# A change to a kernel

A Trainium2 kernel in Tile for eight cores. Each change is traced through the code before it is run; then its result is given, and at the end why.

## The inputs

From the reference program:

~~~python
D_MODEL = 1024
BATCH = 1
SEQ = 1024
DEPTH = 1
D_MIX = D_MODEL
D_CONV = D_MIX // 2
CONV_GROUPS = 8
CONV_GROUP_DIM = D_CONV // CONV_GROUPS
CONV_WIDTH = 3
GDN_HEADS = 4
GDN_HEAD_DIM = (D_MIX - D_CONV) // GDN_HEADS
GDN_WIDTH = GDN_HEADS * GDN_HEAD_DIM
GDN_CONV_WIDTH = 4
GDN_CHUNK = 64
D_FF = 2816
NORM_EPS = 1e-6
D_IN_PROJ = 3 * D_CONV + 4 * GDN_WIDTH + 2 * GDN_HEADS
kernel_name = 'hybrid_conv_gdn_macaron'
_drawn_inputs = setup_float32
def setup_float32(seed: int = 0) -> dict:
    key = jax.random.key(0)
    ks = jax.random.split(key, 20)
    nrm = lambda k_, shape, fan_in: jax.random.normal(k_, shape, jnp.float32) * (fan_in ** -0.5)
    gain = lambda k_, shape: 1.0 + 0.05 * jax.random.normal(k_, shape, jnp.float32)
    L = DEPTH
    return {
        'x': jax.random.normal(ks[0], (BATCH, SEQ, D_MODEL), jnp.float32),
        'ffn1_norm': gain(ks[1], (L, D_MODEL)),
        'ffn1_w_in': nrm(ks[2], (L, D_MODEL, 2 * D_FF), D_MODEL),
        'ffn1_w_out': nrm(ks[3], (L, D_FF, D_MODEL), D_FF),
        'mix_norm': gain(ks[4], (L, D_MODEL)),
        'w_mix_in': nrm(ks[5], (L, D_MODEL, D_IN_PROJ), D_MODEL),
        'conv_short_w': nrm(ks[6], (L, CONV_WIDTH, D_CONV), CONV_WIDTH),
        'conv_out_norm': gain(ks[7], (L, D_CONV)),
        'gdn_conv_w': nrm(ks[8], (L, GDN_CONV_WIDTH, 3 * GDN_WIDTH), GDN_CONV_WIDTH),
        'gdn_A_log': jnp.log(jax.random.uniform(ks[9], (L, GDN_HEADS), jnp.float32, 1.0, 16.0)),
        'gdn_dt_bias': 1.0 + 0.1 * jax.random.normal(ks[10], (L, GDN_HEADS), jnp.float32),
        'gdn_out_norm': gain(ks[11], (L, GDN_HEAD_DIM)),
        'w_mix_out': nrm(ks[12], (L, D_MIX, D_MODEL), D_MIX),
        'ffn2_norm': gain(ks[13], (L, D_MODEL)),
        'ffn2_w_in': nrm(ks[14], (L, D_MODEL, 2 * D_FF), D_MODEL),
        'ffn2_w_out': nrm(ks[15], (L, D_FF, D_MODEL), D_FF),
        'final_norm': gain(ks[16], (D_MODEL,)),
    }
def setup_float32(seed=0):
    import zlib
    import numpy as np
    out = dict(_drawn_inputs(seed))
    spreads = {}
    factors = {'gdn_A_log': 3.363, 'gdn_dt_bias': 8.0, 'gdn_out_norm': 3.82, 'ffn2_norm': 3.404}
    for name, (base, spread) in spreads.items():
        noise = np.random.default_rng([zlib.crc32(name.encode()), seed]).standard_normal(out[name].shape)
        drawn = base * np.exp(spread * noise) if base else spread * noise
        out[name] = __import__('jax').numpy.asarray(drawn.astype(out[name].dtype))
    for name, factor in factors.items():
        out[name] = (out[name] * factor).astype(out[name].dtype)
    return out
def setup_inputs():
    return {k: jnp.asarray(v).astype(jnp.bfloat16) for k, v in setup_float32(0).items()}
~~~

## The kernel

This version passes the check below.

~~~python
import numpy as np
from concourse import mybir, bass
from concourse.masks import make_identity
from concourse.replica_groups import logical_to_physical_core_id, get_dma_mask_from_physical
from concourse.libnrt import PhysicalAddress
BF = mybir.dt.bfloat16
F32 = mybir.dt.float32
AF = mybir.ActivationFunctionType
OP = mybir.AluOpType
G8 = [list(range(8))]
POOL = mybir.EngineType.Pool
D = 1024
KD = 8
FH = 1408
NM = 11
H = 64
HL = 3
TH = H + HL
EPS = 1e-6
BIG = 1e30
def input_shard_spec():
    return {
        "ffn1_w_out": (None, "hbm", None),
        "ffn2_w_out": (None, "hbm", None),
    }
def _tables():
    i = np.arange(128)
    p, f = i[:, None], i[None, :]
    b8, b32, b64 = (p // 8 == f // 8), (p // 32 == f // 32), (p // 64 == f // 64)
    low = f < p
    tabs = [
        low & b8,
        low & b32 & ~b8,
        low & b64 & ~b32,
        (p <= f) & b64,
        np.where(low & b64, 0.0, BIG),
        np.where((p <= f) & b64, 0.0, -BIG),
        b64,
    ]
    return np.concatenate([np.asarray(t, np.float32) for t in tabs], axis=1)
def _peer_of(arm, rank):
    mine = arm.logical % 8
    phys = logical_to_physical_core_id(arm.logical - mine + rank, arm.node_id_4) % 128
    pa = PhysicalAddress.from_phys(phys, node_id=arm.node_id_4)
    return pa, get_dma_mask_from_physical(arm.pa.phys % 128, phys)
def _pair_send(tc, cc, dst, src, sem):
    for arm in tc.SwitchCoreId([POOL], n=128):
        pa, mask = _peer_of(arm, (arm.logical % 8) ^ 1)
        cc.remote_dma(dst, src, remote_sem=sem, pid=pa.pnc, routing_id=pa.rid, dma_engine_mask=mask)
        cc.wait_inc(sem, bin(mask).count("1"), acquire=[dst])
class _Plan:
    def __init__(self):
        self.clk = {"PE": 0.0, "V": 0.0, "S": 0.0}
        self.flags = {}
        self.cur = None
    def issue(self, eng, cols):
        cost = {"PE": max(0.034, cols * 0.00052), "V": 0.07 + cols * 0.00104, "S": 0.07 + cols * 0.00095}[eng]
        c = self.cur
        t = self.clk[eng]
        if c is not None:
            t = max(t, c.dep if eng == "PE" else max(c.dep, c.pe + 0.1), c.last.get(eng, 0.0))
        t += cost
        self.clk[eng] = t
        if c is not None:
            if eng == "PE":
                c.pe = t
            else:
                c.last[eng] = t + 0.1
            c.fin = max(c.fin, t)
    def mark(self, name):
        self.flags[name] = (self.cur.fin if self.cur is not None else 0.0) + 0.12
    def until(self, *names):
        while not all(n in self.flags for n in names):
            yield "blocked"
        if self.cur is not None:
            self.cur.dep = max([self.cur.dep] + [self.flags[n] for n in names])
            yield "dep"
    def run(self, *gens):
        live = [_Stream(g) for g in gens]
        while live:
            now = self.clk["PE"] + 0.05
            order = [s for s in live if s.dep <= now] + sorted((s for s in live if s.dep > now), key=lambda s: s.dep)
            for s in order:
                r = s.step(self)
                if r == "done":
                    live.remove(s)
                if r != "blocked":
                    break
            else:
                raise AssertionError("every stream is blocked")
class _Stream:
    def __init__(self, gen):
        self.gen, self.dep, self.pe, self.fin, self.last = gen, 0.0, 0.0, 0.0, {}
    def step(self, plan):
        plan.cur = self
        self.pe = self.fin = self.dep
        self.last = {}
        try:
            r = next(self.gen)
        except StopIteration:
            r = "done"
        plan.cur = None
        if r is None:
            self.dep = self.fin + 0.12
        elif isinstance(r, float):
            self.dep = self.fin + r
        return r
class _Timed:
    def __init__(self, eng, plan, name):
        self._e, self._p, self._n = eng, plan, name
    def __getattr__(self, attr):
        f = getattr(self._e, attr)
        if not callable(f):
            return f
        def call(*args, **kw):
            o = kw.get("out", args[0] if args else None)
            shape = getattr(o, "shape", None)
            if shape is not None and len(shape) > 1:
                self._p.issue(self._n, int(np.prod([int(v) for v in shape[1:]])))
            return f(*args, **kw)
        return call
def kernel(tc, ins, outs):
    nc = tc.nc
    out = outs[0]
    P, SP = nc.gpsimd, nc.sync
    plan = _Plan()
    V, S, PE = (_Timed(e, plan, n) for e, n in ((nc.vector, "V"), (nc.scalar, "S"), (nc.tensor, "PE")))
    tabs = _tables()
    tab_d = nc.inline_tensor(tabs, name="tabs")
    mk = np.ones((8, 12), np.float32)
    mk[0, 0:3] = 0.0
    mk[1, 6:9] = 0.0
    mask_d = nc.inline_tensor(mk, name="halo_mask")
    pid = nc.partition_id()
    hb_ = pid % 2
    peer = (pid + 9 - 2 * hb_) % 8
    with (
        tc.tile_pool(name="c", bufs=1) as cp,
        tc.tile_pool(name="w", bufs=1) as wp,
        tc.tile_pool(name="t", bufs=1) as tp,
        tc.tile_pool(name="mm", bufs=4, space=bass.MemoryType.PSUM) as pmm,
        tc.tile_pool(name="gd", bufs=1, space=bass.MemoryType.PSUM) as pgd,
    ):
        def mmt(shape, dt=F32):
            return pmm.tile(list(shape), dt, tag="mm", name="mm")
        def view(t, off, shape):
            n = int(np.prod(shape[1:]))
            t = t[:, off:off + n]
            return t.rearrange("p (a b) -> p a b", a=shape[1]) if len(shape) == 3 else t
        def gdt(a, *shapes, dt=F32):
            w = 512 if dt == F32 else 1024
            vs = [view(pgd.tile([128, w], dt, tag=f"gd{a}", name="gd", bufs=2), 0, sh) for sh in shapes]
            return vs if len(vs) > 1 else vs[0]
        two = range(2)
        recv1 = [cp.tile([128, KD, TH], BF, name=f"recv1{i}") for i in two]
        recv2 = [cp.tile([128, KD, H], BF, name=f"recv2{i}") for i in two]
        xx2 = [cp.tile([128, 2, KD, H], BF, name=f"xx2{i}") for i in two]
        recva = [cp.tile([128, 8, 192], BF, name=f"recva{i}") for i in two]
        recvs = [cp.tile([128, 8, 64], BF, name=f"recvs{i}") for i in two]
        ogs = cp.tile([128, 8, 512], BF, name="ogs")
        ogd = nc.dram_tensor("ogd", [8, 128, 512], BF)
        S.preload_act_table_set("natural_log_exp_and_others")
        shared = [recv1[i][:] for i in two] + [recv2[i][:] for i in two] + [xx2[i][:, 1] for i in two]
        shared += [recva[i][:] for i in two] + [recvs[i][:] for i in two] + [ogs[:], ogd[:, :, :]]
        with tc.collective(replica_groups=G8, shared_outs=shared, sems=12) as cc:
            era = tc.tile_pool(name="e1", bufs=1)
            ep = era.__enter__()
            x = ins["x"]
            xo = ep.tile([128, D], BF, name="xo")
            xp = ep.tile([128, D], BF, name="xp")
            xh = ep.tile([12, D], BF, name="xh")
            hm = cp.tile([12, 1], F32, name="hm")
            SP.dma_start(out=xo[0:64, :], in_=x[0, bass.ds(pid * H, H), :])
            SP.dma_start(out=xo[64:128, :], in_=x[0, bass.ds(pid * H + 512, H), :])
            SP.dma_start(out=xp[0:64, :], in_=x[0, bass.ds(peer * H, H), :])
            SP.dma_start(out=xp[64:128, :], in_=x[0, bass.ds(peer * H + 512, H), :])
            for i, c in enumerate((pid, peer)):
                S.dma_start(out=xh[6 * i:6 * i + 3, :], in_=x[0, bass.ds((c * H + (1024 - HL)) % 1024, HL), :])
                S.dma_start(out=xh[6 * i + 3:6 * i + 6, :], in_=x[0, bass.ds(c * H + (512 - HL), HL), :])
            S.dma_start(out=hm[:], in_=mask_d[bass.ds(pid, 1), :].rearrange("a b -> b a"))
            identt = cp.tile([128, 128], BF, name="identt")
            make_identity(nc, identt[:])
            ident = identt[:]
            rows = cp.tile([97, 128], BF, name="rows")
            r0 = 0
            for nm, n in (("ffn1_norm", 8), ("mix_norm", 8), ("ffn2_norm", 8), ("final_norm", 8),
                          ("conv_out_norm", 4), ("gdn_out_norm", 1), ("conv_short_w", 12), ("gdn_conv_w", 48)):
                src = ins[nm]
                while len(src.shape) > 1:
                    src = src[0] if src.shape[0] == 1 else src.flatten()
                P.dma_start(out=rows[r0:r0 + n, :], in_=src.rearrange("(a b) -> a b", b=128))
                r0 += n
            ald = cp.tile([128, 8], BF, name="ald")
            P.dma_start(out=ald[:, 0:4], in_=ins["gdn_A_log"][0:1, :].to_broadcast([128, 4]))
            P.dma_start(out=ald[:, 4:8], in_=ins["gdn_dt_bias"][0:1, :].to_broadcast([128, 4]))
            wba = cp.tile([128, KD, 8], BF, name="wba")
            wmi = ins["w_mix_in"][0].rearrange("(k p) n -> p k n", p=128)
            issued = []
            def ring():
                return wp.tile([128, 4096], BF, name="wblk", tag="wblk", bufs=10)
            def wdma(o, i):
                d = SP.dma_start(out=o, in_=i)
                if len(issued) >= 3:
                    tc.add_manual_dep(d.ins, issued[-3].ins.name,
                                      mybir.DependencyInfo(mybir.DependencyClass.Sync, mybir.DependencyReason.DATA), reason="")
                issued.append(d)
            def load_cols(src, w):
                t = ring()
                views = []
                for c in range(0, w, 256):
                    n = min(256, w - c)
                    v = t[:, c * 8:(c + n) * 8].rearrange("p (k n) -> p k n", k=8)
                    wdma(v, src[:, :, bass.ds(c, n)])
                    views.append(v)
                return lambda m, k: views[m // 2][:, k, (m % 2) * 128:(m % 2) * 128 + 128]
            def load_in(name):
                wi = ins[name + "_w_in"][0].rearrange("(k p) n -> p k n", p=128)
                res = []
                for c0, w in ((0, 512), (512, 512), (1024, 384)):
                    ga = load_cols(wi[:, :, bass.ds(hb_ * FH + c0, w)], w)
                    ua = load_cols(wi[:, :, bass.ds(hb_ * FH + (2816 + c0), w)], w)
                    res.append((ga, ua))
                return res
            def load_rows(src, nk):
                ts = []
                for k0 in range(0, nk, 4):
                    n = min(4, nk - k0)
                    t = ring()[:, 0:n * D].rearrange("p (k n) -> p k n", k=n)
                    for a in range(0, n, 2):
                        b = min(n, a + 2)
                        wdma(t[:, a:b], src[:, k0 + a:k0 + b])
                    ts.append(t)
                return lambda k, d: ts[k // 4][:, k % 4, d * 128:(d + 1) * 128]
            def load_out(name):
                return load_rows(ins[name + "_w_out"][0].rearrange("(m p) n -> p m n", p=128), NM)
            wmix = {}
            def load_mix(nm, c0):
                wmix[nm] = load_cols(wmi[:, :, c0:c0 + 512], 512)
            f1i = load_in("ffn1")
            tabA = ep.tile([128, 384], F32, name="tabA")
            tab = cp.tile([128, 512], F32, name="tab")
            S.dma_start(out=tabA[:], in_=tab_d[:, 0:384])
            S.dma_start(out=tab[:], in_=tab_d[:, 384:896])
            S.dma_start(out=wba[:], in_=wmi[:, :, 3584:3592])
            f1o = load_out("ffn1")
            load_mix("k", 2048)
            load_mix("v", 2560)
            load_mix("q", 1536)
            load_mix("cc", 512)
            load_mix("ch", 1024)
            onesd = cp.tile([128, 128], BF, name="onesd")
            ones1 = cp.tile([128, 128], BF, name="ones1")
            onesq = cp.tile([128, 128], BF, name="onesq")
            onesv = cp.tile([128, 128], BF, name="onesv")
            onesf = cp.tile([128, 128], F32, name="onesf")
            eps1 = cp.tile([128, 1], F32, name="eps1")
            epsq = cp.tile([128, 1], F32, name="epsq")
            V.memset(eps1[:], EPS)
            V.memset(onesd[:], 1.0 / D)
            V.memset(ones1[:], 1.0)
            V.memset(onesq[:], 128.0)
            V.memset(onesv[:], 1.0 / 128)
            V.memset(onesf[:], 1.0)
            V.memset(epsq[:], 128.0 * EPS)
            def rms_pow(out_, in_, eps, scale=1.0):
                n = in_.shape[0]
                S.activation(out_, in_, AF.Ln, bias=(epsq if eps > 2 * EPS else eps1)[:n], scale=scale)
                S.activation(out_, out_, AF.Exp, scale=-0.5)
            def sigmoid(dst, tmp, x):
                S.activation(tmp, x, AF.Exp, scale=-1.0)
                S.activation(tmp, tmp, AF.Ln, bias=1.0)
                S.activation(dst, tmp, AF.Exp, scale=-1.0)
            xnT = ep.tile([128, KD, 4, TH], BF, name="xnT")
            vec = cp.tile([128, 97], F32, name="vec")
            g_f1, g_mx, g_f2, g_fin = (vec[:, i * 8:(i + 1) * 8] for i in range(4))
            g_cv, g_gd = vec[:, 32:36], vec[:, 36:37]
            def x_norm(src, n, nm, eng):
                xn = ep.tile([128, D], BF, name="xn", bufs=3)
                ss = ep.tile([128, 1], F32, name="ss", bufs=3)
                if eng == "s":
                    S.activation(xn[:n], src[:n], AF.Square, accum_out=ss[:n])
                else:
                    V.scalar_tensor_tensor(out=xn[:n], in0=src[:n], scalar=1.0, in1=src[:n], op0=OP.mult, op1=OP.mult,
                                           accum_out=ss[:n])
                rs = ep.tile([128, 1], F32, name="rs", bufs=3)
                rms_pow(rs[:n], ss[:n], EPS, scale=1.0 / D)
                V.tensor_scalar(out=xn[:n], in0=src[:n], scalar1=rs[:n], scalar2=None, op0=OP.mult)
                ps = mmt((128, KD, n), BF)
                for k in range(KD):
                    PE.transpose(ps[:, k, :], xn[:n, k * 128:(k + 1) * 128], ident[:n, :n])
                return ps
            po_ = x_norm(xo, 128, "o", "s")
            vps = gdt(0, (128, 97), dt=BF)
            PE.transpose(vps[:], rows[:], ident[0:97, 0:97])
            V.tensor_copy(vec[:], vps[:])
            g4 = g_f1.unsqueeze(2).unsqueeze(3)
            def x_evac(ps, s):
                V.tensor_tensor(out=xnT[:, :, s:s + 2, HL:], in0=ps[:].rearrange("p k (a b) -> p k a b", a=2),
                                in1=g4.to_broadcast([128, KD, 2, H]), op=OP.mult)
            x_evac(po_, 0)
            V.tensor_scalar(out=xh[:], in0=xh[:], scalar1=hm[:], scalar2=None, op0=OP.mult)
            ph_ = x_norm(xh, 12, "h", "s")
            V.tensor_tensor(out=xnT[:, :, :, 0:HL], in0=ph_[:].rearrange("p k (a b) -> p k a b", a=4),
                            in1=g4.to_broadcast([128, KD, 4, HL]), op=OP.mult)
            x_evac(x_norm(xp, 128, "p", "v"), 2)
            def phase1(pool, fi, n, rhs, h):
                for m in range(NM):
                    ga, ua = fi[m // 4]
                    pg, pu = mmt((128, n)), mmt((128, n))
                    for w, ps in ((ga, pg), (ua, pu)):
                        for k in range(KD):
                            PE.matmul(ps[:], lhsT=w(m % 4, k), rhs=rhs(k), start=k == 0, stop=k == KD - 1)
                    sg = pool.tile([128, n], F32, name="sg", bufs=2)
                    sigmoid(sg[:], sg[:], pg[:])
                    V.tensor_tensor(out=sg[:], in0=pg[:], in1=sg[:], op=OP.mult)
                    V.tensor_tensor(out=h(m), in0=pu[:], in1=sg[:], op=OP.mult)
            def phase2(fo, h, n, sink):
                for dd in range(2):
                    ps = mmt((128, 4, n))
                    for d in range(4):
                        for m in range(NM):
                            PE.matmul(ps[:, d, :], lhsT=fo(m, dd * 4 + d), rhs=h(m), start=m == 0, stop=m == NM - 1)
                    sink(slice(dd * 4, dd * 4 + 4), ps)
            h1 = tp.tile([128, NM, 4 * TH], BF, name="hid", tag="hid", bufs=1)
            phase1(ep, f1i, 4 * TH, lambda k: xnT[:, k, :, :].rearrange("p a b -> p (a b)"), lambda m: h1[:, m, :])
            load_mix("cb", 0)
            load_mix("z", 3072)
            wmo = load_rows(ins["w_mix_out"][0].rearrange("(k p) n -> p k n", p=128), 8)
            tabb = cp.tile([128, 512], BF, name="tabb")
            V.tensor_copy(tabb[:, 0:384], tabA[:])
            V.tensor_copy(tabb[:, 384:512], tab[:, 384:512])
            tb = lambda i: tabb[:, min(i, 3) * 128:min(i, 3) * 128 + 128]
            tf = lambda i: tab[:, (i - 3) * 128:(i - 2) * 128]
            diag = cp.tile([128, 60, 128], BF, name="diag")
            P.tensor_tensor(out=diag[:], in0=ident.unsqueeze(1).to_broadcast([128, 60, 128]),
                            in1=vec[:, 37:97].unsqueeze(2).to_broadcast([128, 60, 128]), op=OP.mult)
            xT = cp.tile([128, KD, 2, TH], BF, name="xT")
            for src, n in ((xo, 128), (xh, 12)):
                ps = mmt((128, KD, n), BF)
                for k in range(KD):
                    PE.transpose(ps[:, k, :], src[:n, k * 128:(k + 1) * 128], ident[:n, :n])
                if n == 128:
                    V.tensor_copy(xT[:, :, :, HL:], ps[:].rearrange("p k (a b) -> p k a b", a=2))
                else:
                    V.tensor_copy(xT[:, :, :, 0:HL], ps[:, :, 0:6].rearrange("p k (a b) -> p k a b", a=2))
            adp = cp.tile([128, 2, 2], F32, name="adp")
            ald4 = ald[:].rearrange("p (c j h) -> p c j h", c=2, j=2)
            V.tensor_copy(adp[0:64], ald4[0:64, :, :, 0])
            V.tensor_copy(adp[64:128], ald4[64:128, :, :, 1])
            ea = cp.tile([128, 2], F32, name="ea")
            S.activation(ea[:], adp[:, 0, :], AF.Exp)
            seg = lambda s: (lambda m: h1[:, m, s * TH:(s + 1) * TH])
            b2 = lambda a, n=128: a.unsqueeze(1).to_broadcast([128, 2, n])
            st = [dict() for _ in two]
            until, mark = plan.until, plan.mark
            def ffn1_peer(a):
                send = tp.tile([128, KD, TH], BF, name="send1", tag="send", bufs=2)
                phase2(f1o, seg(2 + a), TH, lambda sl, ps: S.activation(send[:, sl, :], ps[:], AF.Copy, scale=0.5))
                _pair_send(tc, cc, recv1[a][:], send[:], cc.sems[a])
                xr = tp.tile([128, KD, TH], F32, name="xr", tag="f2k", bufs=3)
                P.tensor_tensor(out=xr[:], in0=recv1[a][:], in1=xT[:, :, a, :], op=OP.add)
                st[a]["xr"] = xr
            def ffn1_own(a):
                q = st[a]
                xr = q["xr"]
                hr = tp.tile([128, KD, TH], F32, name="hr", bufs=2)
                hb = tp.tile([128, KD, TH], BF, name="hb", bufs=2)
                sq = tp.tile([128, KD, TH], BF, name="sq", tag="sq", bufs=2)
                q.update(hr=hr, hb=hb, sq=sq)
                h = seg(a)
                for dd in two:
                    ps = mmt((128, 4, TH))
                    sl = slice(dd * 4, dd * 4 + 4)
                    for d in range(4):
                        for m in range(NM):
                            PE.matmul(ps[:, d, :], lhsT=f1o(m, dd * 4 + d), rhs=h(m), start=m == 0, stop=m == NM - 1)
                        if d < 3:
                            yield "free"
                    V.scalar_tensor_tensor(out=hr[:, sl, :], in0=ps[:], scalar=0.5, in1=xr[:, sl, :], op0=OP.mult, op1=OP.add)
                    S.activation(sq[:, sl, :], hr[:, sl, :], AF.Square)
                    V.tensor_tensor(out=hb[:, sl, :], in0=hr[:, sl, :], in1=g_mx[:, sl].unsqueeze(2).to_broadcast([128, 4, TH]), op=OP.mult)
                    yield "free"
            def rstd(a):
                q = st[a]
                sq, hb = q["sq"], q["hb"]
                ps = mmt((128, 128))
                for k in range(KD):
                    PE.matmul(ps[:, 0:TH], lhsT=onesd[:], rhs=sq[:, k, :], start=k == 0, stop=k == KD - 1)
                for hs in (slice(0, 64), slice(64, 128)):
                    for k in range(KD):
                        PE.matmul(ps[hs, 88:89], lhsT=sq[:, k, HL:], rhs=onesd[:, 0:1], start=k == 0, stop=k == KD - 1)
                    for k in range(KD):
                        PE.matmul(ps[hs, 80:88], lhsT=hb[:, k, HL:], rhs=wba[:, k, :], start=k == 0, stop=k == KD - 1)
                rb = tp.tile([128, TH], F32, name="rb", bufs=2)
                rms_pow(rb[:], ps[:, 0:TH], EPS)
                rt = tp.tile([128, 1], F32, name="rt", bufs=2)
                rms_pow(rt[:], ps[:, 88:89], EPS)
                ba = tp.tile([128, 2, 2], F32, name="ba", bufs=2)
                ps4 = ps[:, 80:88].rearrange("p (c j h) -> p c j h", c=2, j=2)
                V.tensor_scalar(out=ba[0:64], in0=ps4[0:64, :, :, 0], scalar1=rt[0:64], scalar2=None, op0=OP.mult)
                V.tensor_scalar(out=ba[64:128], in0=ps4[64:128, :, :, 1], scalar1=rt[64:128], scalar2=None, op0=OP.mult)
                q["rb"] = rb
                q["ba"] = ba
            def uproj(a, nm):
                hb, rb = st[a]["hb"], st[a]["rb"]
                dst = gp.tile([128, 4, TH], BF, name=f"u{nm}", tag="u", bufs=6)
                ps = mmt((128, 4, TH))
                for j in range(4):
                    for k in range(KD):
                        PE.matmul(ps[:, j, :], lhsT=wmix[nm](j, k), rhs=hb[:, k, :], start=k == 0, stop=k == KD - 1)
                    if j < 3:
                        yield "free"
                V.tensor_tensor(out=dst[:], in0=ps[:], in1=rb[:].unsqueeze(1).to_broadcast([128, 4, TH]), op=OP.mult)
                st[a]["u" + nm] = dst
                mark(f"{nm}{a}")
                yield "free"
            def gate(a):
                q = st[a]
                ba = q["ba"]
                t2 = lambda nm, w=2: gp.tile([128, w], F32, name=nm, bufs=2)
                sp, y, g = t2("sp"), t2("y"), t2("g")
                V.tensor_tensor(out=y[:], in0=ba[:, 1, :], in1=adp[:, 1, :], op=OP.add)
                V.scalar_tensor_tensor(out=sp[:], in0=y[:], scalar=-1.0, in1=y[:], op0=OP.mult, op1=OP.min)
                bexp, beta, nbeta = t2("bexp"), t2("beta"), t2("nbeta")
                S.activation(bexp[:], ba[:, 0, :], AF.Exp, scale=-1.0)
                S.activation(sp[:], sp[:], AF.Exp)
                S.activation(sp[:], sp[:], AF.Ln, bias=1.0)
                yield
                V.tensor_scalar(out=bexp[:], in0=bexp[:], scalar1=1.0, scalar2=None, op0=OP.add)
                V.reciprocal(beta[:], bexp[:])
                V.tensor_scalar(out=nbeta[:], in0=beta[:], scalar1=-1.0, scalar2=None, op0=OP.mult)
                V.scalar_tensor_tensor(out=sp[:], in0=y[:], scalar=0.0, in1=sp[:], op0=OP.max, op1=OP.add)
                V.scalar_tensor_tensor(out=g[:], in0=sp[:], scalar=-1.0, in1=ea[:], op0=OP.mult, op1=OP.mult)
                gm = gp.tile([128, 2, 2], F32, name="gm", bufs=2)
                V.memset(gm[:], 0.0)
                V.tensor_copy(gm[0:64, :, 0], g[0:64, :])
                V.tensor_copy(gm[64:128, :, 1], g[64:128, :])
                elm = gp.tile([128, 2, 2], F32, name="elm", bufs=2)
                V.memset(elm[:], 0.0)
                yield
                rowg = gdt(a, (128, 2, 128))
                gcp = gdt(a, (128, 8))
                PE.matmul(gcp[:, 0:2], lhsT=tf(3), rhs=g[:], start=True, stop=True)
                PE.matmul(gcp[:, 2:4], lhsT=tf(6), rhs=g[:], start=True, stop=True)
                PE.matmul(gcp[:, 4:8], lhsT=onesf[:], rhs=gm[:].rearrange("p a b -> p (a b)"), start=True, stop=True)
                for j in two:
                    PE.matmul(rowg[:, j, :], lhsT=g[:, j:j + 1].to_broadcast([128, 128]), rhs=tf(3), start=True, stop=True)
                gc, ngc = t2("gc", 4), t2("ngc")
                gl = t2("gl", 4)
                V.tensor_copy(gc[:], gcp[:, 0:4])
                S.activation(gl[:], gcp[:, 4:8], AF.Exp)
                eg, bg, el = t2("eg"), t2("bg"), t2("el")
                V.tensor_scalar(out=ngc[:], in0=gc[:, 0:2], scalar1=-1.0, scalar2=None, op0=OP.mult)
                V.tensor_tensor(out=el[:], in0=gc[:, 2:4], in1=gc[:, 0:2], op=OP.subtract)
                d1 = gp.tile([128, 2, 128], F32, name="d1", tag=f"f1k{a}", bufs=3)
                d3 = gp.tile([128, 2, 128], F32, name="d3", tag=f"f1k{a}", bufs=3)
                V.tensor_tensor(out=d1[:], in0=rowg[:], in1=b2(tf(4)), op=OP.add)
                V.tensor_tensor(out=d3[:], in0=rowg[:], in1=b2(tf(5)), op=OP.add)
                erow = gp.tile([128, 2, 128], BF, name="erow", bufs=2)
                S.activation(erow[:], rowg[:], AF.Exp)
                yield
                e1 = gp.tile([128, 2, 128], BF, name="e1", bufs=2)
                e3 = gp.tile([128, 2, 128], BF, name="e3", bufs=2)
                for j in two:
                    S.activation(e1[:, j, :], d1[:, j, :], AF.Exp, scale=-1.0, bias=gc[:, j:j + 1])
                q.update(beta=beta, nbeta=nbeta, e1=e1)
                mark(f"e1{a}")
                yield
                S.activation(eg[:], gc[:, 0:2], AF.Exp)
                S.activation(elm[0:64, :, 0], el[0:64, :], AF.Exp)
                S.activation(elm[64:128, :, 1], el[64:128, :], AF.Exp)
                V.tensor_tensor(out=bg[:], in0=eg[:], in1=beta[:], op=OP.mult)
                yield
                for j in two:
                    S.activation(e3[:, j, :], d3[:, j, :], AF.Exp, bias=ngc[:, j:j + 1])
                q.update(bg=bg, elm=elm, gl=gl, e3=e3, erow=erow)
                mark(f"gate{a}")
            def qkv(a, nm, grp):
                yield from until(f"{nm}{a}")
                u = st[a]["u" + nm]
                ps = mmt((128, 4, H))
                for j in range(4):
                    for tap in range(4):
                        PE.matmul(ps[:, j, :], lhsT=diag[:, 12 + tap * 12 + grp * 4 + j, :], rhs=u[:, j, tap:tap + H],
                                  start=tap == 0, stop=tap == 3)
                s = gp.tile([128, 4, H], BF, name="s_" + nm, tag="s", bufs=5)
                e = gp.tile([128, 4, H], F32, name="se", tag=f"f1k{a}", bufs=3)
                sigmoid(e[:], e[:], ps[:])
                yield
                V.tensor_tensor(out=s[:], in0=ps[:], in1=e[:], op=OP.mult)
                st[a]["s" + nm] = s
                mark(f"s{nm}{a}")
            def l2n(a, nm, ones, eps):
                s = st[a]["s" + nm]
                q2 = gp.tile([128, 4, H], BF, name="q2", tag="tmp", bufs=2)
                V.tensor_tensor(out=q2[:], in0=s[:], in1=s[:], op=OP.mult)
                yield
                ps = mmt((128, 4, H))
                PE.matmul(ps[:], lhsT=ones[:], rhs=q2[:], start=True, stop=True)
                rn = gp.tile([128, 4, H], F32, name="rn", tag=f"f1k{a}", bufs=3)
                rms_pow(rn[:], ps[:], eps)
                yield
                o = gp.tile([128, 2, 128], BF, name="n_" + nm, bufs=2)
                V.tensor_tensor(out=o[:], in0=s[:].rearrange("p (j h) t -> p j (h t)", j=2),
                                in1=rn[:].rearrange("p (j h) t -> p j (h t)", j=2), op=OP.mult)
                st[a]["n" + nm] = o
                yield
            def gdn(a):
                q = st[a]
                m8, m32, m64 = tb(0), tb(1), tb(2)
                yield from qkv(a, "k", 1)
                yield from l2n(a, "k", ones1, EPS)
                kn = q["nk"]
                pk = gdt(a, (128, 2, 128))
                for j in two:
                    PE.matmul(pk[:, j, :], lhsT=kn[:, j, :], rhs=kn[:, j, :], start=True, stop=True)
                yield from until(f"e1{a}")
                ct = lambda nm: gp.tile([128, 2, 128], BF, name=nm, tag=f"ch{a}", bufs=7)
                NL = ct("NL")
                for j in two:
                    V.scalar_tensor_tensor(out=NL[:, j, :], in0=pk[:, j, :], scalar=q["nbeta"][:, j:j + 1], in1=q["e1"][:, j, :],
                                           op0=OP.mult, op1=OP.mult)
                N0 = ct("N0")
                C32 = gp.tile([128, 2, 128], BF, name="C32", bufs=2)
                C64 = gp.tile([128, 2, 128], BF, name="C64", bufs=2)
                V.tensor_tensor(out=N0[:], in0=NL[:], in1=b2(m8), op=OP.mult)
                yield
                tps = gdt(a, (128, 2, 128), dt=BF)
                for j in two:
                    PE.transpose(tps[:, j, :], N0[:, j, :], ident)
                N0T, A0, A0T = ct("N0T"), ct("A0"), ct("A0T")
                S.copy(N0T[:], tps[:])
                V.tensor_tensor(out=A0[:], in0=N0[:], in1=b2(ident), op=OP.add)
                V.tensor_tensor(out=A0T[:], in0=tps[:], in1=b2(ident), op=OP.add)
                V.tensor_tensor(out=C32[:], in0=NL[:], in1=b2(m32), op=OP.mult)
                V.tensor_tensor(out=C64[:], in0=NL[:], in1=b2(m64), op=OP.mult)
                yield
                def chain(*steps):
                    res = []
                    for i, (nm, l, r, add) in enumerate(steps):
                        ps = gdt(a, (128, 2, 128))
                        for j in two:
                            if add is not None and i == 1:
                                PE.matmul(ps[:, j, :], lhsT=ident, rhs=add[:, j, :], start=True, stop=False)
                            PE.matmul(ps[:, j, :], lhsT=l[:, j, :], rhs=r[:, j, :], start=add is None or i == 0, stop=True)
                        o = ct(nm)
                        if i == 1:
                            S.copy(o[:], ps)
                        elif add is not None:
                            V.tensor_tensor(out=o[:], in0=ps, in1=add[:], op=OP.add)
                        else:
                            V.tensor_copy(o[:], ps)
                        res.append(o)
                    return res
                N2T, N2 = chain(("N2T", N0, N0T, None), ("N2", N0T, N0, None))
                yield
                Q1, Q1T = chain(("Q1", N2T, A0, A0), ("Q1T", A0, N2T, A0T))
                N4T, = chain(("N4T", N2, N2T, None))
                yield
                T8T, T8 = chain(("T8T", Q1, N4T, Q1T), ("T8", N4T, Q1, Q1))
                yield
                MT, M = chain(("MT", C32, T8T, None), ("M", T8T, C32, None))
                yield
                Y, YT = chain(("Y", MT, T8, T8), ("YT", T8, MT, T8T))
                M2T, = chain(("M2T", M, MT, None))
                yield
                T32T, = chain(("T32T", Y, M2T, YT))
                yield from until(f"sv{a}", f"gate{a}")
                sv = q["sv"]
                rt_ = lambda nm: gp.tile([128, 2, 256], BF, name=nm, tag=f"r{a}", bufs=3)
                R = rt_("R")
                kps = gdt(a, (128, 2, 128), dt=BF)
                for j in two:
                    PE.transpose(kps[:, j, :], kn[:, j, :], ident)
                kd = gp.tile([128, 2, 2, 128], BF, name="kd", bufs=2)
                for j in two:
                    V.tensor_scalar(out=R[:, j, 128:], in0=kps[:, j, :], scalar1=q["bg"][:, j:j + 1], scalar2=None, op0=OP.mult)
                vps = gdt(a, (128, 2, 128), dt=BF)
                for j in two:
                    PE.transpose(vps[:, j, :], sv[:, 2 * j:2 * j + 2, :].rearrange("p a b -> p (a b)"), ident)
                for j in two:
                    S.activation(R[:, j, 0:128], vps[:, j, :], AF.Copy, scale=q["beta"][:, j:j + 1])
                yield
                for j in two:
                    for hh in two:
                        S.activation(kd[:, j, hh, :], kps[:, j, :], AF.Copy, scale=q["elm"][:, j, hh:hh + 1])
                MFT, = chain(("MFT", C64, T32T, None))
                def rhs_step(nm, l, r, add):
                    o = rt_(nm)
                    for j in two:
                        ps = gdt(a, (128, 256))
                        if add is not None and j == 1:
                            PE.matmul(ps[:], lhsT=ident, rhs=add[:, j, :], start=True, stop=False)
                        PE.matmul(ps[:], lhsT=l[:, j, :], rhs=r[:, j, :], start=add is None or j == 0, stop=True)
                        if j == 1:
                            S.copy(o[:, j, :], ps[:])
                        elif add is not None:
                            V.tensor_tensor(out=o[:, j, :], in0=ps[:], in1=add[:, j, :], op=OP.add)
                        else:
                            V.tensor_copy(o[:, j, :], ps[:])
                    return o
                X0 = rhs_step("X0", T32T, R, None)
                yield
                X = rhs_step("X", MFT, X0, X0)
                q["X"] = X
                mark(f"X{a}")
                yield
                sa = gp.tile([128, 4, 2, 192], BF, name="sa", bufs=1)
                for j in two:
                    pa_, pb_ = gdt(a, (128, 2, 128), (128, 2, 128))
                    PE.matmul(pa_[:], lhsT=X[:, j, 128:], rhs=kd[:, j], start=True, stop=True)
                    for hh in two:
                        PE.matmul(pb_[:, hh, :], lhsT=kd[:, j, hh, :], rhs=X[:, j, 0:128], start=True, stop=True)
                    for hh in two:
                        h = 2 * j + hh
                        V.scalar_tensor_tensor(out=sa[:, h, 0, 0:128], in0=ident, scalar=q["gl"][:, h:h + 1], in1=pa_[:, hh, :],
                                               op0=OP.mult, op1=OP.subtract)
                    S.copy(sa[:, 2 * j:2 * j + 2, :, 128:192], pb_[:].rearrange("p h (a b) -> p h a b", a=2))
                    V.tensor_copy(sa[:, 2 * j:2 * j + 2, 1, 0:128], sa[:, 2 * j:2 * j + 2, 0, 0:128])
                n = cc.remote_dma_broadcast_einops(recva[a][:], sa[:].rearrange("p a b f -> p (a b) f"), remote_sem=cc.sems[2 + a],
                                                   rearrange="R p S f -> S p R f")
                cc.wait_inc(cc.sems[2 + a], n, acquire=[recva[a][:]])
                mark(f"sa{a}")
            def scan(a):
                stt = gp.tile([128, 8, 64], BF, name="stt", bufs=1)
                if a == 0:
                    V.memset(stt[:, 0, :], 0.0)
                    V.tensor_copy(stt[:, 1, :], recva[0][:, 0, 128:192])
                else:
                    V.tensor_copy(stt[:, 0, :], carry[:])
                yield
                for r in range(1 - a, 8 - a):
                    ps = gdt(a, (128, 64))
                    PE.matmul(ps[:], lhsT=recva[a][:, r, 0:128], rhs=stt[:, r, :], start=True, stop=True)
                    V.tensor_tensor(out=stt[:, r + 1, :] if r < 7 else carry[:], in0=ps[:], in1=recva[a][:, r, 128:192], op=OP.add)
                    if r == 6:
                        n = cc.remote_dma_broadcast_einops(recvs[a][:], stt[:], remote_sem=cc.sems[4 + a], rearrange="R p S f -> S p R f")
                        cc.wait_inc(cc.sems[4 + a], n, acquire=[recvs[a][:]])
                    yield
            def attn(a):
                q = st[a]
                yield from qkv(a, "q", 0)
                yield from l2n(a, "q", onesq, 128.0 * EPS)
                kn, qn = q["nk"], q["nq"]
                pq = mmt((128, 2, 128))
                for j in two:
                    PE.matmul(pq[:, j, :], lhsT=kn[:, j, :], rhs=qn[:, j, :], start=True, stop=True)
                atT, qd, qe = (gp.tile([128, 2, 128], BF, name=nm, bufs=2) for nm in ("atT", "qd", "qe"))
                yield from until(f"gate{a}")
                V.tensor_tensor(out=atT[:], in0=pq[:], in1=q["e3"][:], op=OP.mult)
                V.tensor_tensor(out=qd[:], in0=qn[:], in1=q["erow"][:], op=OP.mult)
                yield
                yield from until(f"X{a}")
                X = q["X"]
                pw = mmt((128, 2, 128))
                for j in two:
                    PE.matmul(pw[:, j, :], lhsT=X[:, j, 128:], rhs=atT[:, j, :], start=True, stop=True)
                V.tensor_tensor(out=qe[:], in0=qd[:], in1=pw[:], op=OP.subtract)
                q.update(atT=atT, qe=qe)
                mark(f"attn{a}")
            def short_conv(a):
                q = st[a]
                yT = tp.tile([128, 8, H], BF, name="yT", bufs=2)
                f1 = lambda nm: gp.tile([128, 4, H], F32, name=nm, tag=f"f1k{a}", bufs=3)
                yield from until(f"cc{a}", f"ch{a}")
                V.tensor_tensor(out=q["ucc"][:], in0=q["ucc"][:], in1=q["uch"][:], op=OP.mult)
                yield
                yield from until(f"cb{a}")
                pc = mmt((128, 4, H))
                for j in range(4):
                    for tap in range(3):
                        PE.matmul(pc[:, j, :], lhsT=diag[:, tap * 4 + j, :], rhs=q["ucc"][:, j, 1 + tap:1 + tap + H],
                                  start=tap == 0, stop=tap == 2)
                yc = f1("yc")
                V.tensor_tensor(out=yc[:], in0=pc[:], in1=q["ucb"][:, :, HL:], op=OP.mult)
                yield
                y2 = gp.tile([128, 4, H], BF, name="y2", tag="tmp", bufs=2)
                S.activation(y2[:], yc[:], AF.Square)
                yield
                ps = mmt((128, 4, H))
                PE.matmul(ps[:], lhsT=tb(6), rhs=y2[:], start=True, stop=True)
                rc = f1("rc")
                rms_pow(rc[:], ps[:], EPS, scale=1.0 / 64)
                yield
                V.tensor_tensor(out=rc[:], in0=rc[:], in1=g_cv.unsqueeze(2).to_broadcast([128, 4, H]), op=OP.mult)
                V.tensor_tensor(out=yT[:, 0:4, :], in0=yc[:], in1=rc[:], op=OP.mult)
                q["yT"] = yT
                yield from until(f"z{a}")
                ze = f1("ze")
                sigmoid(ze[:], ze[:], q["uz"][:, :, HL:])
                yield
                zs = gp.tile([128, 4, H], BF, name="zs", bufs=2)
                V.scalar_tensor_tensor(out=zs[:], in0=q["uz"][:, :, HL:], scalar=g_gd, in1=ze[:], op0=OP.mult, op1=OP.mult)
                q["zs"] = zs
                mark(f"conv{a}")
            def mix_out(a):
                q = st[a]
                yield from until(f"conv{a}", f"attn{a}")
                yT, X, atT, qe, zs = (q[n] for n in ("yT", "X", "atT", "qe", "zs"))
                po = gdt(a, (128, 2, 128))
                S4 = recvs[a][:].rearrange("p (h a) f -> p h (a f)", a=2)
                for j in two:
                    PE.matmul(po[:, j, :], lhsT=X[:, j, 0:128], rhs=atT[:, j, :], start=True, stop=False)
                    for hh in two:
                        sl = slice(hh * 64, hh * 64 + 64)
                        PE.matmul(po[:, j, sl], lhsT=S4[:, 2 * j + hh, :], rhs=qe[:, j, sl], start=False, stop=hh == 1)
                o2 = gp.tile([128, 2, 128], BF, name="o2", tag="tmp", bufs=2)
                S.activation(o2[:], po[:], AF.Square)
                f1 = lambda nm: gp.tile([128, 2, 128], F32, name=nm, tag=f"f1k{a}", bufs=3)
                ogt = f1("ogt")
                v4 = lambda t: t[:].rearrange("p (j h) t -> p j (h t)", j=2)
                V.tensor_tensor(out=ogt[:], in0=po[:], in1=v4(zs), op=OP.mult)
                yield
                ps = gdt(a, (128, 2, 128))
                PE.matmul(ps[:], lhsT=onesv[:], rhs=o2[:], start=True, stop=True)
                ro = f1("ro")
                rms_pow(ro[:], ps[:], EPS)
                yield
                V.tensor_tensor(out=yT[:, 4:8, :].rearrange("p (j h) t -> p j (h t)", j=2), in0=ogt[:], in1=ro[:], op=OP.mult)
                yield
                h2 = q["hr"][:, :, HL:]
                sq2 = tp.tile([128, KD, H], BF, name="sq2", tag="sq", bufs=2)
                hg = tp.tile([128, KD, H], F32, name="hg", tag="f2k", bufs=3)
                for dd in two:
                    ps = gdt(a, (128, 4, H))
                    for d in range(4):
                        for k in range(KD):
                            PE.matmul(ps[:, d, :], lhsT=wmo(k, dd * 4 + d), rhs=yT[:, k, :], start=k == 0, stop=k == KD - 1)
                    sl = slice(dd * 4, dd * 4 + 4)
                    V.tensor_tensor(out=h2[:, sl, :], in0=ps[:], in1=h2[:, sl, :], op=OP.add)
                    S.activation(sq2[:, sl, :], h2[:, sl, :], AF.Square)
                    yield
                V.tensor_tensor(out=hg[:], in0=h2, in1=g_f2.unsqueeze(2).to_broadcast([128, KD, H]), op=OP.mult)
                yield from colnorm(a, sq2, hg, xx2[a][:, 0])
                q["h2"] = h2
                _pair_send(tc, cc, xx2[a][:, 1], xx2[a][:, 0], cc.sems[6 + a])
                mark(f"mix{a}")
            def colnorm(a, sqt, hg, dst):
                ps = gdt(a, (128, H))
                for k in range(KD):
                    PE.matmul(ps[:], lhsT=onesd[:], rhs=sqt[:, k, :], start=k == 0, stop=k == KD - 1)
                r = tp.tile([128, H], F32, name="r2", bufs=2)
                rms_pow(r[:], ps[:], EPS)
                yield
                c4 = lambda t: t.rearrange("p (c k) t -> p c k t", c=2)
                if len(dst.shape) == 3:
                    dst = c4(dst)
                V.tensor_tensor(out=dst, in0=c4(hg[:]), in1=r[:].unsqueeze(1).unsqueeze(1).to_broadcast([128, 2, 4, H]), op=OP.mult)
                yield
            def ffn2_in(a):
                if a == 0:
                    st[0]["hid2"] = tp.tile([128, 2, NM, 2, H], BF, name="hid2", tag="hid", bufs=1)
                hid = st[0]["hid2"][:, a]
                for m in range(NM):
                    ga, ua = f2i[m // 4]
                    pg, pu = mmt((128, 2, H)), mmt((128, 2, H))
                    for w, ps in ((ga, pg), (ua, pu)):
                        for k in range(KD):
                            PE.matmul(ps[:], lhsT=w(m % 4, k), rhs=xx2[a][:, :, k, :], start=k == 0, stop=k == KD - 1)
                    sg = tp.tile([128, 2, H], F32, name="sg2", bufs=3)
                    sigmoid(sg[:], sg[:], pg[:])
                    V.tensor_tensor(out=sg[:], in0=pg[:], in1=sg[:], op=OP.mult)
                    V.tensor_tensor(out=hid[:, m], in0=pu[:], in1=sg[:], op=OP.mult)
                    yield "free"
                st[a]["hid"] = hid
            def ffn2_peer(a):
                hid = st[a]["hid"]
                send = tp.tile([128, KD, H], BF, name="send2", tag="send", bufs=2)
                phase2(f2o, lambda m: hid[:, m, 1, :], H, lambda sl, ps: S.activation(send[:, sl, :], ps[:], AF.Copy, scale=0.5))
                _pair_send(tc, cc, recv2[a][:], send[:], cc.sems[8 + a])
                h2r = tp.tile([128, KD, H], F32, name="h2r", tag="f2k", bufs=3)
                P.tensor_tensor(out=h2r[:], in0=recv2[a][:], in1=st[a]["h2"], op=OP.add)
                st[a]["h2r"] = h2r
            def ffn2_own(a):
                hid, h2r = st[a]["hid"], st[a]["h2r"]
                sq3 = tp.tile([128, KD, H], BF, name="sq3", tag="sq", bufs=2)
                def sink(sl, ps):
                    V.scalar_tensor_tensor(out=h2r[:, sl, :], in0=ps[:], scalar=0.5, in1=h2r[:, sl, :], op0=OP.mult, op1=OP.add)
                    S.activation(sq3[:, sl, :], h2r[:, sl, :], AF.Square)
                    V.tensor_tensor(out=h2r[:, sl, :], in0=h2r[:, sl, :], in1=g_fin[:, sl].unsqueeze(2).to_broadcast([128, 4, H]), op=OP.mult)
                phase2(f2o, lambda m: hid[:, m, 0, :], H, sink)
                yield
                oT = tp.tile([128, 4, 2, H], BF, name="oT", bufs=1)
                yield from colnorm(a, sq3, h2r, oT[:].rearrange("p k c t -> p c k t"))
                ps = gdt(a, (128, 4, 128), dt=BF)
                for k in range(4):
                    PE.transpose(ps[:, k, :], oT[:, k].rearrange("p c t -> p (c t)"), ident)
                ot = tp.tile([128, 512], BF, name="ot", bufs=1)
                V.tensor_copy(ot[:].rearrange("p (a b) -> p a b", a=4), ps[:])
                og, pat = (ogd[:, :, :], "R p f -> S R p f") if a == 0 else (ogs[:], "R p f -> S p R f")
                n = cc.remote_dma_broadcast_einops(og, ot[:], remote_sem=cc.sems[10 + a], repeat=pat)
                cc.wait_inc(cc.sems[10 + a], n, acquire=[og])
                mark(f"og{a}")
            def store(a):
                for c in two:
                    ov = out[0, a * 512:(a + 1) * 512, c * 512:(c + 1) * 512]
                    eng = SP if c == 0 else S
                    if a == 0:
                        eng.dma_start(out=ov.rearrange("(r t) f -> r t f", t=H), in_=ogd[:, c * 64:(c + 1) * 64, :])
                    else:
                        eng.dma_start(out=ov.rearrange("(r t) f -> t r f", t=H), in_=ogs[c * 64:(c + 1) * 64])
            def half_stream(a):
                yield from gdn(a)
                yield 3.0
                yield from scan(a)
                yield 2.6
                yield from mix_out(a)
            def fill():
                yield from ffn1_own(1)
                yield from uproj(0, "v")
                rstd(1)
                mark("rstd1")
                yield "free"
                yield from uproj(1, "k")
                mark("kb")
                yield from uproj(0, "q")
                yield from uproj(1, "v")
                yield from uproj(1, "q")
                for a in two:
                    for nm in ("cc", "ch", "cb", "z"):
                        yield from uproj(a, nm)
                yield from until("mix0")
                yield 2.5
                yield from ffn2_in(0)
            def late(a, flag, g_):
                yield from until(flag)
                yield from g_
            era.__exit__(None, None, None)
            gpool = tc.tile_pool(name="g", bufs=1, reuse_waits="tile")
            gp = gpool.__enter__()
            carry = gp.tile([128, 64], BF, name="carry")
            f2i = load_in("ffn2")
            f2o = load_out("ffn2")
            ET = mybir.EngineType
            with tc.manual_schedule(engines={ET.PE, ET.DVE, ET.Activation, ET.Pool}):
                ffn1_peer(0)
                ffn1_peer(1)
                plan.run(ffn1_own(0))
                rstd(0)
                plan.run(uproj(0, "k"))
                plan.run(half_stream(0), gate(0), late(0, "sk0", qkv(0, "v", 2)),
                         late(1, "kb", half_stream(1)), late(1, "rstd1", gate(1)), late(1, "sk1", qkv(1, "v", 2)),
                         late(0, "q0", attn(0)), short_conv(0), late(1, "q1", attn(1)), short_conv(1), fill())
                plan.run(ffn2_in(1))
                ffn2_peer(0)
                ffn2_peer(1)
                plan.run(ffn2_own(0))
                plan.run(ffn2_own(1))
            store(0)
            store(1)
            gpool.__exit__(None, None, None)
~~~

## The check

Each version is built for the chip and then run in the instruction-level simulator with its race detector on. The run must end, and the outputs must be finite and agree with the reference within bounds. A version can fail by a data race, a semaphore race, a deadlock, NaN or inf, wrong values, a read of memory that it has not written, or a refusal by the build. The simulator fills memory that was never written with NaN and refuses most reads of bytes that still belong to an earlier tile. Tile gives a tile its slot at its first write; tiles of one tag take their slots in the order in which the code first writes them, while other ready work may be reordered; a deadlock over slots is found when the kernel is built. The race detector takes semaphore waits and drains, with what follows from them, as order. Queue order serves between TensorE's matmuls and transposes, except in the row-tile case below; on another engine it does not order a compute instruction's write after an earlier compute instruction's read, whatever the distance. It also counts as data races, when nothing orders them, two engines on one PSUM bank and 32-partition quadrant, reads included; two matmuls from different row tiles of one tiling mode into one bank and quadrant; and two Pool instructions in which different Q7 cores both read or both write the same 16 partitions, the cores being counted from each operand's start partition. A wait on an engine's compute instruction covers its earlier compute instructions. Most reads of SBUF or PSUM bytes last written under another tensor's name are refused, padding included.

## Change 1, to the kernel above

~~~diff
--- before.py
+++ after.py
@@ -79,7 +79,10 @@
         live = [_Stream(g) for g in gens]
         while live:
             now = self.clk["PE"] + 0.05
-            order = [s for s in live if s.dep <= now] + sorted((s for s in live if s.dep > now), key=lambda s: s.dep)
+            late = max(self.clk["V"], self.clk["S"]) > now + 1.0
+            ready = [s for s in live if s.dep <= now]
+            order = [s for s in ready if not late or s is live[0] or s.light]
+            order += sorted((s for s in live if s.dep > now), key=lambda s: s.dep) + [s for s in ready if s not in order]
             for s in order:
                 r = s.step(self)
                 if r == "done":
@@ -90,7 +93,7 @@
                 raise AssertionError("every stream is blocked")
 class _Stream:
     def __init__(self, gen):
-        self.gen, self.dep, self.pe, self.fin, self.last = gen, 0.0, 0.0, 0.0, {}
+        self.gen, self.light, self.dep, self.pe, self.fin, self.last = gen, False, 0.0, 0.0, 0.0, {}
     def step(self, plan):
         plan.cur = self
         self.pe = self.fin = self.dep
@@ -100,6 +103,8 @@
         except StopIteration:
             r = "done"
         plan.cur = None
+        if r != "blocked":
+            self.light = r == "free"
         if r is None:
             self.dep = self.fin + 0.12
         elif isinstance(r, float):
~~~

### Trace

1. The diff, hunk by hunk.
 - Hunk 1, `_Plan.run`: adds `late`, true when the modelled V or S clock exceeds `now + 1.0`. When late, ready streams are kept only if they are `live[0]` or `light`. Future streams follow, and held ready streams come last.
 - Hunk 2: `_Stream` gains `light = False`.
 - Hunk 3: `light` becomes `r == "free"` after any non-blocked step.
 - No shape, index, semaphore or operand changes. What changes is the trace order on PE, DVE, Activation and Pool under `tc.manual_schedule`, and with it the slot order of tags such as `f1k{a}`, `gd{a}` and `mm`, and for `u` the place of the readers among the writes.

2. Can the picker run dry? `order` still holds every live stream, because held ones are appended. "every stream is blocked" needs the same true blockage as before. `late` as a local does not collide, since the kernel's `late(...)` lives in another scope.

3. Are values needed by name still traced first?
 - `until` guards `nbeta`, `e1`, `gate`, `sv` and `X`.
 - `q["nk"]` in `attn` and `carry` in `scan(1)` have no flag. `half_stream(0)` is `live[0]`, so half 0 is favoured.
 - `half_stream(1)` precedes `attn(1)` in the list, and `kb` is marked three projections before `q1`.
 - Data order follows from Tile's semaphores, so a new order alone creates no race.

4. Start of the main run, with PE at 0 after `uproj(0,"k")`: V is about 0.45 and S about -1.65.
 - `half_stream(0)` issues qkv at about 0.8. Its three S operations of 0.313 put S at 2.55 with PE at 1.31, so late holds.
 - Fill steps once, then `gate(0)` runs step 2. Fill continues, and gate step 3 comes at about 2.5.

5. Question: can `pk` take a `gd0` slot before `rowg` and `gcp`?
 - `gd{a}` has `bufs=2`. `pk = gdt(a, ...)` is written and then waits at `yield from until(f"e1{a}")`.
 - Gate step 3 takes both slots before it can mark `e1`. If `pk` came first, `rowg` would wait for `pk`'s reader, which waits for `e1`.
 - For half 0, step 3 is traced at about 2.5, while `half_stream(0)` is still between its qkv steps. Order holds there.

6. The same question for half 1.
 - `gate(1)` opens at `rstd1`, near PE 6.3, and `half_stream(1)` at `kb`, near 8.1.
 - Neither is `live[0]`, and both yield `None`, so neither is light. Both advance mainly in non-late windows, where `half_stream(1)` has the earlier list place.
 - Near 6 to 8 the windows go to l2n of half 0, gate step 4 and qkv v, so `gate(1)` is not clearly started before `kb`.
 - A window opens when the lag falls under 1 µs. A just-stepped stream is ready only about 1.1 µs later, so `gate(1)` often gets the next window. But `half_stream(0)` keeps adding V work in its chain, which can postpone windows past that readiness.
 - `half_stream(1)` needs about five steps to `pk`; `gate(1)` needs three to `rowg`. The margin is small and not closed by any `until`.

7. Tag `u`, `bufs=6`, in fill order: k0, v0, k1, q0, v1, q1, then cc0 on k0, ch0 on v0, cb0 on k1, z0 on q0, cc1 on v1, ch1 on q1, cb1 on cc0, z1 on ch0.
 - Before, fill was last in `live`, so every ready consumer was traced ahead of it. Now fill is light and overtakes held consumers.
 - If z0's `V.tensor_tensor(out=dst[:]...)` is traced before `attn(0)`'s qkv matmuls, DVE waits for a later PE instruction. PE may stop earlier on a chain matmul that needs DVE, which closes a cycle.
 - An estimate puts z0 near 18 µs. S has about 10 µs for roughly 9 µs of earlier work, so this is close rather than certain.

8. Tag `f1k{a}`, `bufs=3`: `d3` lives to the last gate step, and `se`, `rn` and `yc` share the tag. Holding the gate stretches `d3`; with `se_v`, `yc` and `rc` four would be wanted. The list order of non-late windows makes this less likely.

9. Weighing: no operand, semaphore or address fault appears. The exposed point is that slot reuse was kept safe by fill's low priority and by the gate keeping pace, and both are now inverted whenever V or S lag. The leading forecast is a build-time slot deadlock, with `gd1` (`pk` against `rowg`) or `u` as the likeliest place. The estimated margins leave a pass nearly as likely.

Verdict before the run: it deadlocks (chance of passing: 45 in 100).

### Result

The version deadlocked.

~~~text
concourse.bass_interp.DeadlockException: Deadlock detected!
Tile uz_2480 (needed by I-2525, InstTensorTensor from kernel.py::125) is waiting for a slot of tag 'u' of pool 'g' (bufs=6); all of that tag's slots are held by ucb_2143, ucb_2429, ucc_2005, ucc_2262, uch_2380, uz_2194.
Tile wblk_620 (needed by I-621, InstDMACopy from kernel.py::207) is waiting for a slot of tag 'wblk' (without tag= or offset=, a tile's tag is its name) of pool 'w' (bufs=10); all of that tag's slots are held by wblk_554, wblk_557, wblk_596, wblk_599, wblk_602, wblk_605, wblk_608, wblk_611, wblk_614, wblk_617.
If the tiles on a line above must be live at the same time, raise bufs= for their tag or give some of them another tag.
Core 0, ins I-2529, InstTensorTensor from kernel.py::125 deadlocked waiting for instruction I-2525, InstTensorTensor from kernel.py::125 to start in instruction I-2529
Core 0, ins I-2538, InstTensorCopy from kernel.py::125 deadlocked waiting for instruction I-2529, InstTensorTensor from kernel.py::125 to start in instruction I-2538
Core 0, ins I-2555, InstMatmult from kernel.py::125 deadlocke
~~~

## Trying a fix

Step 7 found it, one projection early: uz_2480 is z1, not z0. The six holders are cc0, cb0, z0, cc1, ch1 and cb1, so `short_conv(0)` was held back too long. A repair can keep light `fill` from writing a seventh live `u`; counting covers every projection. The message is cut.

~~~diff
--- before.py
+++ after.py
@@ -53,4 +53,5 @@
         self.clk = {"PE": 0.0, "V": 0.0, "S": 0.0}
         self.flags = {}
+        self.held = 0
         self.cur = None
     def issue(self, eng, cols):
@@ -409,4 +410,7 @@
             def uproj(a, nm):
                 hb, rb = st[a]["hb"], st[a]["rb"]
+                while plan.held >= 6:
+                    yield "blocked"
+                plan.held += 1
                 dst = gp.tile([128, 4, TH], BF, name=f"u{nm}", tag="u", bufs=6)
                 ps = mmt((128, 4, TH))
@@ -489,4 +493,5 @@
                         PE.matmul(ps[:, j, :], lhsT=diag[:, 12 + tap * 12 + grp * 4 + j, :], rhs=u[:, j, tap:tap + H],
                                   start=tap == 0, stop=tap == 3)
+                plan.held -= 1
                 s = gp.tile([128, 4, H], BF, name="s_" + nm, tag="s", bufs=5)
                 e = gp.tile([128, 4, H], F32, name="se", tag=f"f1k{a}", bufs=3)
@@ -670,4 +675,5 @@
                 yield from until(f"cc{a}", f"ch{a}")
                 V.tensor_tensor(out=q["ucc"][:], in0=q["ucc"][:], in1=q["uch"][:], op=OP.mult)
+                plan.held -= 1
                 yield
                 yield from until(f"cb{a}")
@@ -679,4 +685,5 @@
                 yc = f1("yc")
                 V.tensor_tensor(out=yc[:], in0=pc[:], in1=q["ucb"][:, :, HL:], op=OP.mult)
+                plan.held -= 2
                 yield
                 y2 = gp.tile([128, 4, H], BF, name="y2", tag="tmp", bufs=2)
@@ -698,4 +705,5 @@
                 V.scalar_tensor_tensor(out=zs[:], in0=q["uz"][:, :, HL:], scalar=g_gd, in1=ze[:], op0=OP.mult, op1=OP.mult)
                 q["zs"] = zs
+                plan.held -= 1
                 mark(f"conv{a}")
             def mix_out(a):
~~~

Each projection now starts only when at most five `u` tiles still lack a traced last reader, so its slot never depends on a later instruction. Every consumer of the six live tiles can advance without the next projection, so the picker cannot run dry. A blocked step keeps `light`. The remaining risk is the altered order after the block, where `f1k{a}` or `gd1` could show a second slot cycle that the first one hid. Chance of passing: 72 in 100.

The patched version passed the check.

The run confirms that counting live `u` tiles cures the deadlock for the check; it was not run on a chip. "one projection early" is false: z0 is the tenth `u` tile and z1 the fourteenth, four later. "Every consumer of the six live tiles can advance without the next projection" is false too: `short_conv(0)` with cc0 live waits for ch0 and then for cb0. At most two of the six tiles can wait so, and the consumers of the others can advance, so the picker still does not run dry. The count is taken before a projection's matmuls, though the slot is taken at its DVE write, so the guard can hold a projection back earlier than its slot requires. `f1k{a}` and `gd{a}` still have no such guard.

## Why change 1 failed

Slots are given in traced order, so before the nth tile of `u` is written, the last readers of n - 6 earlier ones must have run. A reader traced after that write can still run first only if it is on another engine and nothing ahead of it needs the write. For z1 that is eight, and seven were free: the first six and ch0. The eighth is likely cc0, read last by the `pc` matmuls. The message shows I-2529 and I-2538 waiting in turn behind I-2525, the write of z1, and a matmul, I-2555, stopped as well: that fits a PE queue that cannot reach the missing reader. Before the change `fill` stood last in `live`, behind every ready consumer.

On a chip. The build stops while the instructions are being ordered, so no program exists and nothing reaches a chip.

The trace in hindsight. The forecast was right. Step 7 decided it: `fill` overtakes held consumers of tag `u`.

Its pair was wrong: z0 before `attn(0)`'s qkv did not stall; z1 did. Its "cb1 on cc0" is false: both tiles are held together. Its "z1 on ch0" is false too: ch0 was already free, and z1 still found no slot.

Step 5's claim that `rowg` would wait for `pk`'s reader is false: `gcp` is written first, and its readers, the `gc` copy and the `gl` exponential, need nothing of `rowg`, so `rowg` can take the slot that `gcp` frees. Step 6's "about five steps to `pk`" is one low by the count that gives `gate(1)` three: six yields precede it (two "dep", one in qkv after the sigmoid, three in l2n); three precede `rowg`.

Step 9 named `gd1` and `u` as equals; the message lists no `gd` tag. The orders in steps 6 to 8 rested on estimated clocks. The `gd1` and `f1k` doubts are not reported; the patched version met neither as a deadlock.

To carry over. When a change to a trace-order picker under `tc.manual_schedule` lets a producer stream overtake its consumers, count for each rotating tag the tiles written against `bufs` plus the tiles whose last reader is already traced, through to the producer's last tile. Where that count fails, the order is still safe if the missing reader is on another engine, and its queue can reach it and it can itself run without the blocked write or anything behind that write.
